# A change to a kernel

A Trainium2 kernel in Tile for eight cores. Each change is traced through the code before it is run; then its result is given, and at the end why.

## The inputs

From the reference program:

~~~python
D_MODEL = 1024
BATCH = 1
SEQ = 512
DEPTH = 1
PLE_DIM = 256
ROPE_THETA = 500000.0
EPS = 1e-6
NEG_INF = -1e30
MIX_WIDTH = D_MODEL
MLA_V_DIM = 64
MLA_NOPE_DIM = 64
MLA_ROPE_DIM = 32
MLA_QK_DIM = MLA_NOPE_DIM + MLA_ROPE_DIM
MLA_WIDTH = MIX_WIDTH // 2
MLA_HEADS = MLA_WIDTH // MLA_V_DIM
MLA_Q_RANK = 3 * D_MODEL // 8
MLA_KV_RANK = 4 * MLA_V_DIM
Q_BLOCK = 128
DIL_HEAD_DIM = 64
DIL_WIDTH = MIX_WIDTH - MLA_WIDTH
DIL_HEADS = DIL_WIDTH // DIL_HEAD_DIM
DIL_ROT_DIM = DIL_HEAD_DIM // 4
DIL_PATTERNS = ((128, 1), (512, 4), (2048, 16))
IN_SPLITS = (MLA_Q_RANK, MLA_KV_RANK, MLA_ROPE_DIM, DIL_WIDTH, DIL_WIDTH, DIL_WIDTH)
IN_WIDTH = sum(IN_SPLITS)
PEER_KEYS = 128
PEER_EXPERTS = PEER_KEYS * PEER_KEYS
PEER_HEADS = 8
PEER_QDIM = 128
PEER_HALF = PEER_QDIM // 2
PEER_TOPK = 16
PEER_CHUNK = 128
kernel_name = "hybrid_mla_dilswa_peer_encoder"
_first_inputs = setup_float32
_narrow_inputs = setup_float32
~~~

The reference program's inputs, by name, type and shape, before any split over the cores:

~~~text
x: bfloat16 [1, 512, 1024]
p: bfloat16 [1, 1, 512, 256]
g_mix: bfloat16 [1, 1024]
w_in: bfloat16 [1, 1024, 2208]
g_cq: bfloat16 [1, 384]
w_uq: bfloat16 [1, 384, 768]
g_ckv: bfloat16 [1, 256]
w_ukv: bfloat16 [1, 256, 1024]
g_out_mla: bfloat16 [1, 512]
g_out_dil: bfloat16 [1, 512]
w_out: bfloat16 [1, 1024, 1024]
g_ffn: bfloat16 [1, 1024]
w_peer_q: bfloat16 [1, 1024, 1024]
peer_keys1: bfloat16 [1, 128, 64]
peer_keys2: bfloat16 [1, 128, 64]
peer_u: bfloat16 [1, 16384, 1024]
peer_v: bfloat16 [1, 16384, 1024]
g_ple: bfloat16 [1, 1024]
w_ple_gate: bfloat16 [1, 1024, 1024]
w_ple_proj: bfloat16 [1, 256, 1024]
g_final: bfloat16 [1024]
~~~

## The kernel

This version passes the check below. Parts that the changes do not touch are left out, as marked.

~~~python
import numpy as np
import ml_dtypes
import concourse.bass as bass
from concourse import mybir
BF = mybir.dt.bfloat16
HF = mybir.dt.float16
F32 = mybir.dt.float32
I32 = mybir.dt.int32
ACT = mybir.ActivationFunctionType
ALU = mybir.AluOpType
AX = mybir.AxisListType
EPS = 1e-6
ALL = ("core_a", "core_b", "hbm")
GROUPS = [list(range(8))]
NEG = -30000.0
def input_shard_spec():
    return {
# ... lines 18 to 23 stand in the diff
    }
def _mult(d):
    d = np.abs(d)
    c = (d <= 64).astype(np.float32)
    c += ((d % 4 == 0) & (d <= 256)).astype(np.float32)
    c += (d % 16 == 0).astype(np.float32)
    return c
def _rope_t(seq, rot):
    inv = 500000.0 ** (-np.arange(0, rot, 2, dtype=np.float32) / rot)
    ang = (np.arange(seq, dtype=np.float32)[:, None] * inv[None, :].astype(np.float32)).T
    c, s = np.cos(ang), np.sin(ang)
    return np.concatenate([c, c], 0), np.concatenate([-s, s], 0)
def kernel(tc, ins, outs):
    nc = tc.nc
    out = outs[0]
    bf = ml_dtypes.bfloat16
    pidx = np.arange(128)
    def pack(parts):
        cols, offs, o = [], {}, 0
        for nm, a in parts:
            a = np.ascontiguousarray(a).view(np.uint16).reshape(128, -1)
            cols.append(a)
# ... lines 46 to 52 stand in the diff
    cm, sm = _rope_t(512, 32)
    cd, sd = _rope_t(512, 16)
    qs = 96.0 ** -0.5
# ... lines 56 to 79 stand in the diff
    ropeo_d = nc.inline_tensor(ropeo.astype(np.float32), name="c_ro")
    x, w_in, out_t = ins["x"], ins["w_in"], out
    order = {mybir.EngineType.PE, mybir.EngineType.Activation, mybir.EngineType.DVE}
    with (tc.sbuf_pool(name="cst", bufs=1) as cp, tc.psum_pool(name="psum", bufs=1) as pp,
          tc.manual_schedule(engines=order)):
        nc.scalar.preload_act_table_set("natural_log_exp_and_others")
        SYNC = mybir.DependencyInfo(mybir.DependencyClass.Sync, mybir.DependencyReason.SCHED_ONLY)
        def ps(shape, dt, tag, name):
# ... lines 88 to 94 stand in the diff
        gcol = cp.tile([128, 37], F32, name="gcol")
        hT = cp.tile([128, 8, 64], F32, name="hT")
        xnT = cp.tile([128, 8, 64], HF, name="xnT")
        pproj = cp.tile([128, 8, 64], F32, name="pproj")
        halves = cp.tile([128, 128], BF, name="halves")
        ones = cp.tile([128, 128], BF, name="ones")
        iotaM = cp.tile([128, 128, 16], BF, name="iotaM")
        iotai = cp.tile([128, 128], I32, name="iotai")
        iotar = cp.tile([128, 16], BF, name="iotar")
        epst = cp.tile([128, 4], F32, name="epst")
        one = cp.tile([128, 1], F32, name="one")
# ... lines 106 to 109 left out
        def a_(nm, dt=BF):
            o0, o1 = offa[nm]
            return cat[:, o0:o1].bitcast(dt) if dt != BF else cat[:, o0:o1]
        def c_(nm, dt=BF):
            o0, o1 = offc[nm]
            return cct[:, o0:o1].bitcast(dt) if dt != BF else cct[:, o0:o1]
# ... lines 116 to 122 left out
        def gb(cols, t):
            return cols.unsqueeze(2).broadcast_to([128, cols.shape[-1], t])
        with tc.sbuf_pool(name="front", bufs=1) as fp:
# ... lines 126 to 131 left out
            wcl = [nc.sync.dma_start(
# ... lines 133 to 143 left out
            G_FFN, G_PLE, G_FIN, G_CQ, G_CKV, G_OUT = 0, 8, 16, 24, 27, 29
            bg = []
            def bload(o, i):
                d = nc.sync.dma_start(out=o, in_=i)
                if len(bg) >= 4:
                    tc.add_manual_dep(d.ins, bg[-4].ins.name, SYNC, reason="few loads in flight")
                bg.append(d)
            def gload(o, nm, p):
                nc.sync.dma_start(out=o, in_=(ins[nm][0, :] if nm != "g_final" else ins[nm][:]).rearrange(
# ... lines 153 to 156 left out
            cbt = fp.tile([128, nb], BF, name="cbt")
            dcs = fp.tile([128, 2, 512], HF, name="dcs")
            rms = fp.tile([96, 2, 512], HF, name="rms")
            nc.gpsimd.memset(dcs[0:64, 0, :], 0.125)
            nc.gpsimd.memset(dcs[64:128, 0, :], 1.0)
            nc.gpsimd.memset(dcs[:, 1, :], 0.0)
# ... lines 163 to 170 stand in the diff
            gload(grow[24:32, 0:64], "g_out_mla", 64)
            gload(grow[24:32, 64:128], "g_out_dil", 64)
            gload(grow[0:8, :], "g_ffn", 128)
            gload(grow[8:16, :], "g_ple", 128)
            gload(grow[16:24, :], "g_final", 128)
            wout = fp.tile([128, 8, 1024], BF, name="wout")
            uns = []
            pu, pv = ins["peer_u"], ins["peer_v"]
            def load_u(e):
                un = cp.tile([128, 1024], BF, tag="un", bufs=6, name=f"un{e}")
                bload(un[:], pu[0, 128 * e:128 * e + 128, :])
                uns.append(un)
            for e in range(6):
                load_u(e)
            for hf in range(2):
                for r4 in range(2):
                    b0 = 512 * hf + 256 * r4
                    bload(wout[64 * hf:64 * hf + 64, 4 * r4:4 * r4 + 4, :],
                          ins["w_out"][0, b0:b0 + 256, :].rearrange("(r p) f -> p r f", p=64))
            kk = cp.tile([128, 128], BF, name="kk")
# ... lines 191 to 199 stand in the diff
                o0, o1 = offb[nm]
                return cbt[:, o0:o1].bitcast(dt) if dt != BF else cbt[:, o0:o1]
            identh, ident = a_("identh", HF), a_("ident")
            nc.vector.memset(ones[:], 1.0)
            nc.vector.memset(halves[:], 0.0)
            nc.vector.memset(halves[0:64, 0:64], 1.0)
# ... lines 206 to 208 left out
            def warm(n):
                w = ps([128, 512], F32, "u", f"warm{len(warmed)}")
                warmed.append(w)
# ... lines 212 to 214 left out
            csend = fp.tile([128, 6, 64], HF, name="csend")
            nc.vector.memset(csend[:, 5, :], 0.0)
            vd = fp.tile([128, 4, 128], HF, name="vd")
            nc.vector.memset(vd[:, :, 0:64], 1.0)
            vm = fp.tile([128, 4, 128], HF, name="vm")
# ... lines 220 to 223 left out
            tp = ps([128, 8, 64], BF, "tr", "tp_xo")
# ... lines 225 to 230 left out
            xg = fp.tile([128, 8, 64], F32, tag="xg", bufs=2, name="xg0")
# ... lines 232 to 237 left out
            for d in wcl[2:]:
                tc.add_manual_dep(d.ins, xodone.ins.name, SYNC, reason="behind the broadcast of x")
            X0 = cp.tile([128, 8, 8, 64], HF, name="X0", tag="XT")
            with tc.collective(replica_groups=GROUPS, shared_outs=[X0[:]], sems=1, stream="x") as cc:
                inc = cc.remote_dma_broadcast_einops(
                    X0[:], xoT[:], remote_sem=cc.sems[0], repeat="R p k f -> S p k R f")
                cc.wait_inc(cc.sems[0], inc, acquire=[X0[:]])
# ... lines 245 to 250 left out
            t1 = b_("t1")
            tbneg = fp.tile([128, 896], BF, name="tbneg")
            nc.vector.tensor_scalar(tbneg[:], t1, 0.0, NEG, ALU.is_equal, ALU.mult)
            osend = fp.tile([128, 512], HF, name="osend")
            class Head:
                pass
            def head(masked, nm):
                hd = Head()
                hd.masked, hd.nm = masked, nm
                hd.PT = fp.tile([128, 4, 4, 128], HF, name="PT" + nm)
                hd.P = {}
                return hd
            def score(hd, i):
                S = ps([128, 512], F32, "mm", f"S{hd.nm}{i}")
                nc.tensor.matmul(S[:], lhsT=hd.q[:, 128 * i:128 * i + 128], rhs=hd.k[:, :], start=True,
                                 stop=not hd.masked)
                if hd.masked:
                    nc.tensor.matmul(S[:], lhsT=ident, rhs=tbneg[:, 128 * (3 - i):128 * (3 - i) + 512],
                                     start=False, stop=True)
                m = fp.tile([128, 1], F32, tag="m", name=f"m{hd.nm}{i}", bufs=4)
                nc.vector.tensor_reduce(m[:], S[:], AX.X, ALU.max, negate=True)
                P = fp.tile([128, 512], HF, tag="P", name=f"P{hd.nm}{i}", bufs=4)
                nc.scalar.activation(P[:], S[:], ACT.Exp, bias=m[:])
                hd.P[i] = P
            def turn(hd, i):
                pt = ps([128, 4, 128], HF, "tr", f"pt{hd.nm}{i}")
                for kt in range(4):
                    nc.tensor.transpose(pt[:, 3 - kt, :], hd.P[i][:, 128 * kt:128 * kt + 128], identh)
                if hd.masked:
                    nc.vector.tensor_tensor(
                        hd.PT[:, :, i, :], pt[:],
# ... lines 282 to 296 stand in the diff
                    nc.tensor.transpose(tpu[:, k, :], uns[e][:, 128 * k:128 * k + 128], ident)
                if act:
                    nc.scalar.copy(uT[:, e, :, :], tpu[:])
                else:
                    nc.vector.tensor_scalar(uT[:, e, :, :].bitcast(I32), tpu[:].bitcast(I32), 0, None, ALU.bitwise_or)
            D, M = head(True, "d"), head(False, "m")
            D.v, M.v = vd, vm
            qkp = ps([128, 512], F32, "mm", "qkp")
# ... lines 305 to 307 left out
            qks = fp.tile([128, 512], HF, name="qks")
            nc.scalar.copy(qks[:], qkp[:])
            vps = ps([128, 4, 64], F32, "mm", "vdps")
            def vproj(i):
                for k in range(8):
                    nc.tensor.matmul(vps[:, i, :], lhsT=X0[:, k, 2 * i:2 * i + 2, :].rearrange("p a b -> p (a b)"),
# ... lines 314 to 320 stand in the diff
            nc.vector.tensor_tensor(rb[:], qkr[:], dcs[:, 1, :], ALU.mult)
            D.q = fp.tile([64, 512], HF, name="qdT")
            D.k = fp.tile([64, 512], HF, name="kdT")
            nc.vector.tensor_tensor(D.k[:], ra[64:128, :], rb[64:128, :], ALU.add)
            nc.vector.tensor_tensor(D.q[:], ra[0:64, :], rb[0:64, :], ALU.add)
            for i in range(1, 4):
                vproj(i)
            nc.scalar.copy(vd[:, :, 64:128], vps[:])
            ct = ps([128, 6, 64], F32, "mm", "ct")
            for c in (5, 0, 1, 2, 3, 4):
                for k in range(8):
                    if c < 5:
                        nc.tensor.matmul(ct[:, c, :], lhsT=wc[:, k, 128 * c:128 * c + 128], rhs=xoT[:, k, :],
                                         start=(k == 0), stop=(k == 7))
# ... lines 335 to 350 stand in the diff
            stat_r(rc[:, 1, :], [(ones[:], sqc[:, k, :]) for k in range(3, 5)], 256, ssc[:, 1, :], "k")
            nc.vector.tensor_tensor(csend[:, 0:3, :], cg[:, 0:3, :], bc(rc[:, 0, :], 3), ALU.mult)
            nc.vector.tensor_tensor(csend[:, 3:5, :], cg[:, 3:5, :], bc(rc[:, 1, :], 2), ALU.mult)
            krp = ps([96, 64], F32, "tr", "krp")
            pmh = b_("pm", HF)
            nc.tensor.matmul(krp[:], lhsT=pmh[64:96, :], rhs=krs[64:96, :], start=True, stop=True)
            kra = fp.tile([96, 128], F32, name="kra")
            nc.vector.tensor_tensor(kra[64:96, 0:64], krs[64:96, :], ropeo_t[64:96, 0:64], ALU.mult)
            nc.vector.tensor_tensor(kra[64:96, 64:128], krp[64:96, :], ropeo_t[64:96, 64:128], ALU.mult)
            nc.vector.tensor_tensor(csend[64:96, 5, :], kra[64:96, 0:64], kra[64:96, 64:128], ALU.add)
            C = fp.tile([128, 6, 8, 64], HF, name="C")
            with tc.collective(replica_groups=GROUPS, shared_outs=[C[:]], sems=1, stream="c") as cc:
# ... lines 363 to 428 stand in the diff
                    orecv[:], osend[:].rearrange("p (s f) -> p s f", s=8), remote_sem=cc.sems[0],
                    rearrange="R p S f -> S p R f")
                cc.wait_inc(cc.sems[0], inc, acquire=[orecv[:]])
            gps2 = ps([128, 32], BF, "u", "gpsb")
# ... lines 433 to 442 stand in the diff
            nc.vector.tensor_tensor(og[:], orecv[:], gb(gcol[:, G_OUT:G_OUT + 8], 64), ALU.mult)
            ro = fp.tile([128, 64], F32, name="ro")
            sso = ps([128, 64], F32, "tr", "sso")
            stat_r(ro[:], [(halves[:], sqo[:, k, :]) for k in range(8)], 512, sso[:], "o")
            mx = fp.tile([128, 8, 64], HF, name="mx")
            nc.vector.tensor_tensor(mx[:], og[:], bc(ro[:], 8), ALU.mult)
            sqh = fp.tile([128, 8, 64], BF, tag="sq", bufs=2, name="sqh")
            hg = fp.tile([128, 8, 64], F32, tag="xg", bufs=2, name="hg")
            ssh = ps([128, 64], F32, "tr", "ssh")
            for n in range(2):
                ch = slice(4 * n, 4 * n + 4)
                hp = ps([128, 4, 64], F32, "mm", f"hp{n}")
# ... lines 455 to 459 left out
                nc.vector.tensor_tensor(hT[:, ch, :], hp[:], xraw[:, ch, :], ALU.add)
                nc.scalar.activation(sqh[:, ch, :], hT[:, ch, :], ACT.Square)
                nc.vector.tensor_tensor(hg[:, ch, :], hT[:, ch, :], gb(gcol[:, G_FFN + 4 * n:G_FFN + 4 * n + 4], 64),
                                        ALU.mult)
            rh = fp.tile([128, 64], F32, name="rh")
            stat_r(rh[:], [(ones[:], sqh[:, k, :]) for k in range(8)], 1024, ssh[:], "h")
            xndone = nc.vector.tensor_tensor(xnT[:], hg[:], bc(rh[:], 8), ALU.mult)
            first_late = len(bg)
            po = cp.tile([64, 256], BF, name="po")
            bload(po[:], ins["p"][0, 0, :, :])
            wpr = cp.tile([128, 2, 1024], BF, name="wpr")
# ... lines 471 to 488 stand in the diff
                ap = ps([128, 512], F32, "mm", f"ap{e}")
                for k in range(8):
                    nc.tensor.matmul(ap[:], lhsT=uT[:, e, k, :], rhs=XT[:, :, k, :], start=(k == 0), stop=(k == 7))
                nc.scalar.activation(A[:, e, :, :, :].rearrange("p j r t -> p r j t"),
                                     ap[:].rearrange("p (r j t) -> p r j t", r=8, j=4), ACT.Gelu)
            Grs, oh = {}, {}
            def onehot(j):
                o1 = qp.tile([128, 128, 16], BF, tag="o1", name=f"o1_{j}", bufs=2)
                o2 = qp.tile([128, 128, 16], BF, tag="o2", name=f"o2_{j}", bufs=2)
                def pb(s):
                    return pix[:, s, 16 * j:16 * j + 16].unsqueeze(1).broadcast_to([128, 128, 16])
                nc.vector.tensor_tensor(o2[:], iotaM[:], pb(1), ALU.is_equal)
                nc.vector.tensor_tensor(o1[:], iotaM[:], pb(0), ALU.is_equal)
                nc.vector.tensor_tensor(o1[:], o1[:], pb(2), ALU.mult)
                oh[j] = (o1, o2)
            def gates(j):
                o1, o2 = oh[j]
                Gs = qp.tile([128, 128, 16], BF, tag="Gs", name=f"Gs{j}", bufs=2)
                for t4 in range(4):
                    gp = ps([128, 4, 128], F32, ("tr", "u")[t4 % 2], f"gp{j}{t4}")
                    for t in range(4):
                        nc.tensor.matmul(gp[:, t, :], lhsT=o2[:, :, 4 * t4 + t], rhs=o1[:, :, 4 * t4 + t],
                                         start=True, stop=True)
                    nc.scalar.copy(Gs[:, :, 4 * t4:4 * t4 + 4].rearrange("p i t -> p t i"), gp[:])
                Gr = qp.tile([128, 8, 16, 16], BF, name=f"Gr{j}")
                with tc.collective(replica_groups=GROUPS, shared_outs=[Gr[:]], sems=1, stream=f"g{j % 2}") as cc:
                    inc = cc.remote_dma_broadcast_einops(
                        Gr[:].rearrange("p r i t -> p r (i t)"), Gs[:].rearrange("p (s i) t -> p s (i t)", s=8),
                        remote_sem=cc.sems[0], rearrange="R p S f -> S p R f")
                    cc.wait_inc(cc.sems[0], inc, acquire=[Gr[:]])
                Grs[j] = Gr
            def weigh(j):
                for e2 in range(2):
                    es = slice(8 * e2, 8 * e2 + 8)
                    nc.vector.tensor_tensor(A[:, es, j, :, :], A[:, es, j, :, :],
                                            Grs[j][:, :, es, :].rearrange("p r e t -> p e r t"), ALU.mult)
            yrs = {}
            ybs = {}
            def second(j, n):
# ... lines 528 to 530 left out
                yp = ps([128, 512], F32, "mm", f"yp{j}{n}")
# ... lines 532 to 539 left out
                with tc.collective(replica_groups=GROUPS, shared_outs=[yr[:]], sems=1, stream=f"y{j % 2}") as cc:
                    inc = cc.remote_dma_broadcast_einops(
                        yr[:], yb[:], remote_sem=cc.sems[0], rearrange="R (S a) f -> S (R a) f")
                    cc.wait_inc(cc.sems[0], inc, acquire=[yr[:]])
                yrs[j] = yr
            sqy = qp.tile([128, 8, 64], BF, name="sqy")
            hgy = qp.tile([128, 8, 64], F32, name="hgy", tag="hgy")
            ry = qp.tile([128, 64], F32, name="ry")
            xpT = qp.tile([128, 8, 64], BF, name="xpT")
            def collect(j):
                js = slice(16 * j, 16 * j + 16)
                yr = yrs[j]
                yt = ps([128, 8, 16], F32, "u", f"yt{j}")
                for c in range(8):
                    nc.tensor.matmul(yt[:, c, :], lhsT=yr[:, 128 * c:128 * c + 128], rhs=c_("sel"), start=True, stop=True)
                nc.vector.tensor_tensor(hT[:, :, js], yt[:], hT[:, :, js], ALU.add)
                nc.vector.tensor_tensor(sqy[:, :, js], hT[:, :, js], hT[:, :, js], ALU.mult)
                nc.vector.tensor_tensor(hgy[:, :, js], hT[:, :, js], gb(gcol[:, G_PLE:G_PLE + 8], 16), ALU.mult)
            def finish_(j):
                js = slice(16 * j, 16 * j + 16)
# ... lines 560 to 602 stand in the diff
                    src = senc[:, b, 128 * s:128 * s + 128]
                    t2 = qp.tile([128, 128], F32, tag="t2", name=f"t2_{b}{s}", bufs=2)
                    nc.vector.max(out=vv[:, b, s, 0:8], in_=src)
                    nc.vector.match_replace(out=t2[:], in_to_replace=vv[:, b, s, 0:8], in_values=src, imm_value=-3e38)
                    nc.vector.max(out=vv[:, b, s, 8:16], in_=t2[:])
            idi = qp.tile([128, 2, 4, 16], I32, name="idi")
            idb = qp.tile([128, 2, 4, 16], BF, name="idb")
# ... lines 610 to 612 left out
            cand = qp.tile([128, 4, NCAND], F32, name="cand")
            o = 0
            for a, n1, n2 in blocks:
                nc.vector.tensor_tensor(
                    cand[:, :, o:o + n1 * n2].rearrange("p b (r c) -> p b r c", r=n1),
                    vv[:, :, 0, a:a + n1].unsqueeze(3).broadcast_to([128, 4, n1, n2]),
                    vv[:, :, 1, 0:n2].unsqueeze(2).broadcast_to([128, 4, n1, n2]), ALU.add)
                o += n1 * n2
            nc.vector.scalar_tensor_tensor(
                cand[:].bitcast(I32), cand[:].bitcast(I32), -256,
                c_("code", I32).unsqueeze(1).broadcast_to([128, 4, NCAND]), ALU.bitwise_and, ALU.bitwise_or)
            tops = qp.tile([128, 4, 16], F32, name="tops")
            for b in range(4):
                t3 = qp.tile([128, NCAND], F32, tag="t3", name=f"t3_{b}", bufs=2)
# ... lines 627 to 629 left out
            ge = qp.tile([128, 4, 16], F32, name="ge")
            nc.vector.tensor_tensor(ge[:], tops[:], tops[:, :, 0:1].broadcast_to([128, 4, 16]), ALU.subtract)
            rki = qp.tile([128, 2, 64], I32, name="rki")
            rkb = qp.tile([128, 2, 64], BF, name="rkb")
            topf = tops[:].bitcast(I32).rearrange("p b k -> p (b k)")
# ... lines 635 to 641 stand in the diff
            for s in range(2):
                e4 = eq[:, 64 * s:64 * s + 64, :].rearrange("p (b k) r -> p b k r", b=4)
                nc.vector.tensor_tensor(
                    e4, e4, idb[:, s, :, :].unsqueeze(2).broadcast_to([128, 4, 16, 16]), ALU.mult)
            val = qp.tile([128, 3, 64], BF, name="val")
            for w in (8, 4, 2):
                nc.vector.tensor_tensor(eq[:, :, 0:w], eq[:, :, 0:w], eq[:, :, w:2 * w], ALU.add)
            nc.vector.tensor_tensor(val[:, 0:2, :].rearrange("p s k -> p (s k)"), eq[:, :, 0], eq[:, :, 1], ALU.add)
            nc.scalar.activation(ge[:], ge[:], ACT.Exp)
            gs = qp.tile([128, 4], F32, name="gs")
            nc.vector.tensor_reduce(gs[:], ge[:], AX.X, ALU.add)
            nc.vector.reciprocal(gs[:], gs[:])
# ... lines 654 to 705 stand in the diff
            sqf = qp.tile([128, 8, 64], BF, name="sqf")
            hgf = qp.tile([128, 8, 64], F32, name="hgf", tag="hgy")
            for n in range(2):
                ch = slice(4 * n, 4 * n + 4)
                gp2 = ps([128, 4, 64], F32, "mm", f"gate{n}")
                for c in range(4):
                    d0 = 128 * (4 * n + c)
                    for k in range(8):
                        nc.tensor.matmul(gp2[:, c, :], lhsT=wpl[:, k, d0:d0 + 128], rhs=xpT[:, k, :],
                                         start=(k == 0), stop=(k == 7))
                nc.vector.tensor_scalar(gt[:, ch, :], gp2[:], -43.0, None, ALU.max)
                nc.scalar.activation(gt[:, ch, :], gt[:, ch, :], ACT.Exp, scale=-1.0)
                nc.scalar.activation(gt[:, ch, :], gt[:, ch, :], ACT.Ln, bias=one[:])
                nc.scalar.activation(gt[:, ch, :], gt[:, ch, :], ACT.Exp, scale=-1.0)
                nc.vector.tensor_tensor(gt[:, ch, :], pproj[:, ch, :], gt[:, ch, :], ALU.mult)
                nc.vector.tensor_tensor(hT[:, ch, :], hT[:, ch, :], gt[:, ch, :], ALU.add)
                nc.scalar.activation(sqf[:, ch, :], hT[:, ch, :], ACT.Square)
# ... lines 723 to 728 left out
            for n in range(2):
# ... lines 730 to 732 left out
                tpo = ps([64, 512], BF, "tr", f"tpo{n}")
                for c in range(4):
                    nc.tensor.transpose(tpo[:, 128 * c:128 * c + 128], ob[:, c, :], ident)
                of = qp.tile([64, 512], BF, name=f"of{n}")
                nc.scalar.copy(of[:], tpo[:])
                ofull = ofs[:, n, :, :]
                with tc.collective(replica_groups=GROUPS, shared_outs=[ofull], sems=1, stream=f"y{n}") as cc:
                    inc = cc.remote_dma_broadcast_einops(
                        ofull, of[:], remote_sem=cc.sems[0], repeat="R p f -> S p R f")
                    cc.wait_inc(cc.sems[0], inc, acquire=[ofull])
                nc.sync.dma_start(out=out_t[0, :, 512 * n:512 * n + 512].rearrange("(r p) f -> p r f", p=64),
                                  in_=ofull)
~~~

## The check

Each version is built for the chip and then run in the instruction-level simulator with its race detector on. The run must end, and the outputs must be finite and agree with the reference within bounds. A version can fail by a data race, a semaphore race, a deadlock, NaN or inf, wrong values, a read of memory that it has not written, or a refusal by the build. The simulator fills memory that was never written with NaN and refuses most reads of bytes that still belong to an earlier tile. Tile gives a tile its slot at its first write; tiles of one tag take their slots in the order in which the code first writes them, while other ready work may be reordered; a deadlock over slots is found when the kernel is built.

## Change 1, to the kernel above

~~~diff
--- before.py
+++ after.py
@@ -18,6 +18,7 @@
         "x": (None, ALL, None),
         "w_uq": (None, None, ALL),
         "w_ukv": (None, None, ALL),
+        "w_peer_q": (None, None, ALL),
         "peer_u": (None, ALL, None),
         "peer_v": (None, ALL, None),
         "p": (None, None, ALL, None),
@@ -46,7 +47,14 @@
             offs[nm] = (o, o + a.shape[1])
             o += a.shape[1]
         return np.concatenate(cols, 1).view(bf), offs, o
-    ca, offa, na = pack([("identh", np.eye(128, dtype=np.float16)), ("ident", np.eye(128, dtype=bf))])
+    pm = np.zeros((128, 96), np.float16)
+    pd = np.zeros((128, 128), np.float16)
+    for j in range(32):
+        pm[64 + (j + 16) % 32, 64 + j] = 1
+    for b0 in (0, 64):
+        for j in range(16):
+            pd[b0 + (j + 8) % 16, b0 + j] = 1
+    ca, offa, na = pack([("identh", np.eye(128, dtype=np.float16)), ("ident", np.eye(128, dtype=bf)), ("pd", pd)])
     ca_d = nc.inline_tensor(ca, name="c_a")
     dd = np.arange(7)
     tb = _mult(128 * (dd[None, :, None] - 3) + pidx[None, None, :] - pidx[:, None, None])
@@ -56,24 +64,15 @@
     rm_d = nc.inline_tensor(np.concatenate([cm * qs, sm * qs], 1).astype(np.float16), name="c_rm")
     rd = np.concatenate([cd, sd], 1)
     rd_d = nc.inline_tensor(np.stack([rd * 0.125, rd]).astype(np.float16), name="c_rd")
-    pm = np.zeros((128, 96), np.float16)
-    pd = np.zeros((128, 128), np.float16)
-    for j in range(32):
-        pm[64 + (j + 16) % 32, 64 + j] = 1
-    for b0 in (0, 64):
-        for j in range(16):
-            pd[b0 + (j + 8) % 16, b0 + j] = 1
     cb, offb, nb = pack([
-        ("pd", pd), ("pm", pm), ("t1", tb.astype(bf))])
+        ("pm", pm), ("t1", tb.astype(bf))])
     cb_d = nc.inline_tensor(cb, name="c_b")
-    i2 = (pidx[:, None] % 64 == np.arange(64)[None, :]).astype(bf)
-    hmask = np.repeat((pidx[:, None] // 64 == np.arange(2)[None, :]).astype(np.float32)[:, :, None], 64, 2).astype(bf)
     blocks = [(0, 1, 16), (1, 1, 8), (2, 2, 5), (4, 4, 3), (8, 8, 1)]
     code = np.concatenate(
         [((a + np.arange(n1))[:, None] * 16 + np.arange(n2)[None, :]).ravel() for a, n1, n2 in blocks])
     NCAND = code.size
     sel = (pidx[:, None] % 16 == np.arange(16)[None, :]).astype(bf)
-    cc_, offc, ncol = pack([("i2", i2), ("hmask", hmask), ("code", np.tile(code.astype(np.int32), (128, 1))),
+    cc_, offc, ncol = pack([("code", np.tile(code.astype(np.int32), (128, 1))),
                             ("sel", sel)])
     cc_d = nc.inline_tensor(cc_, name="c_c")
     ropeo = np.stack([np.concatenate([cm[:, 64 * c:64 * c + 64], sm[:, 64 * c:64 * c + 64]], 1) for c in range(8)])
@@ -88,7 +87,8 @@
             return pp.tile(shape, dt, tag=tag, bufs={"mm": 4, "tr": 2, "u": 2}[tag], name=name)
         uT = cp.tile([128, 16, 8, 128], BF, name="uT")
         vsb = cp.tile([128, 16, 1024], BF, name="vsb")
-        wq = cp.tile([128, 8, 1024], BF, name="wq", tag="wq")
+        wq = cp.tile([128, 8, 128], BF, name="wq")
+        wpl = cp.tile([128, 8, 1024], BF, name="wpl")
         cat = cp.tile([128, na], BF, name="cat")
         cct = cp.tile([128, ncol], BF, name="cct")
         gmix = cp.tile([128, 8], F32, name="gmix")
@@ -163,8 +163,13 @@
             nc.sync.dma_start(out=dcs[0:16, :, :].rearrange("p a c -> p (a c)"), in_=rd_d[0, :, :])
             nc.sync.dma_start(out=dcs[64:80, :, :].rearrange("p a c -> p (a c)"), in_=rd_d[1, :, :])
             bload(cbt[:], cb_d[:, :])
+            wcl.append(bg[-1])
             wuq = fp.tile([128, 3, 96], BF, name="wuq")
             bload(wuq[:], ins["w_uq"][0, :, :].rearrange("(k p) c -> p k c", p=128))
+            wur = fp.tile([128, 3, 96], BF, name="wur")
+            nc.gpsimd.memset(wur[:, :, 0:64], 0.0)
+            nc.gpsimd.tensor_copy(wur[:, :, 64:80], wuq[:, :, 80:96])
+            nc.gpsimd.tensor_copy(wur[:, :, 80:96], wuq[:, :, 64:80])
             wukv = fp.tile([128, 2, 128], BF, name="wukv")
             bload(wukv[:], ins["w_ukv"][0, :, :].rearrange("(k p) c -> p k c", p=128))
             nc.sync.dma_start(out=rms[64:96, :, :].rearrange("p a c -> p (a c)"), in_=rm_d[:, :])
@@ -191,9 +196,7 @@
             bload(kk[:, 0:64], ins["peer_keys1"][0, :, :])
             bload(kk[:, 64:128], ins["peer_keys2"][0, :, :])
             bload(cct[:], cc_d[:, :])
-            for q in range(4):
-                bload(wq[:, 2 * q:2 * q + 2, :],
-                      ins["w_peer_q"][0, 256 * q:256 * q + 256, :].rearrange("(k p) c -> p k c", p=128))
+            bload(wq[:], ins["w_peer_q"][0, :, :].rearrange("(k p) c -> p k c", p=128))
             for e in range(6, 16):
                 load_u(e)
             def b_(nm, dt=BF):
@@ -282,15 +285,18 @@
                         t1[:, 128 * i:128 * i + 512].rearrange("p (a b) -> p a b", a=4), ALU.mult)
                 else:
                     nc.vector.tensor_copy(hd.PT[:, :, i, :], pt[:])
-            def pv_(hd, osl, dsl):
-                O = ps([128, 512], F32, "mm", "O" + hd.nm)
+            def gather(hd):
+                hd.O = ps([128, 512], F32, "mm", "O" + hd.nm)
                 for kt in range(4):
-                    nc.tensor.matmul(O[:], lhsT=hd.v[:, kt, :], rhs=hd.PT[:, 3 - kt, :, :].rearrange("p a b -> p (a b)"),
+                    nc.tensor.matmul(hd.O[:], lhsT=hd.v[:, kt, :],
+                                     rhs=hd.PT[:, 3 - kt, :, :].rearrange("p a b -> p (a b)"),
                                      start=(kt == 0), stop=(kt == 3))
-                rec = fp.tile([128, 512], F32, tag="rec", name="rec" + hd.nm, bufs=1)
-                nc.scalar.activation(rec[osl, :], O[dsl, :], ACT.Ln)
-                nc.scalar.activation(rec[osl, :], rec[osl, :], ACT.Exp, scale=-1.0)
-                nc.vector.tensor_tensor(osend[osl, :], O[osl, :], rec[osl, :], ALU.mult)
+            def denom(hd, osl, dsl):
+                hd.rec = fp.tile([128, 512], F32, name="rec" + hd.nm, tag="r" + hd.nm)
+                nc.scalar.activation(hd.rec[osl, :], hd.O[dsl, :], ACT.Ln)
+                nc.scalar.activation(hd.rec[osl, :], hd.rec[osl, :], ACT.Exp, scale=-1.0)
+            def settle(hd, osl):
+                nc.vector.tensor_tensor(osend[osl, :], hd.O[osl, :], hd.rec[osl, :], ALU.mult)
             def turn_u(e, act=False):
                 tpu = ps([128, 8, 128], BF, "u", f"tpu{e}")
                 for k in range(8):
@@ -314,7 +320,7 @@
                                      rhs=wd[:, k, 128:192], start=(k == 0), stop=(k == 7))
             vproj(0)
             qkr = ps([128, 512], F32, "mm", "qkr")
-            nc.tensor.matmul(qkr[:], lhsT=b_("pd", HF), rhs=qks[:], start=True, stop=True)
+            nc.tensor.matmul(qkr[:], lhsT=a_("pd", HF), rhs=qks[:], start=True, stop=True)
             ra = fp.tile([128, 512], HF, tag="ra", name="ra_d")
             rb = fp.tile([128, 512], HF, tag="rb", name="rb_d")
             nc.vector.tensor_tensor(ra[:], qks[:], dcs[:, 0, :], ALU.mult)
@@ -335,16 +341,47 @@
                     else:
                         nc.tensor.matmul(ct[0:96, c, :], lhsT=wc[:, k, 576:672], rhs=xoT[:, k, :],
                                          start=(k == 0), stop=(k == 7))
+            def mla_qk():
+                qmp = ps([96, 512], F32, "mm", "qmp")
+                qmr = ps([96, 512], F32, "mm", "qmr")
+                for w, o in ((wuq, qmp), (wur, qmr)):
+                    for k in range(3):
+                        nc.tensor.matmul(o[:], lhsT=w[:, k, :], rhs=C[:, k, :, :].rearrange("p a b -> p (a b)"),
+                                         start=(k == 0), stop=(k == 2))
+                M.q = fp.tile([96, 512], HF, name="qmT")
+                M.k = fp.tile([96, 512], HF, name="kmT")
+                nc.scalar.mul(M.q[0:64, :], qmp[0:64, :], 96.0 ** -0.5)
+                ram = fp.tile([128, 512], F32, name="ra_m", tag="rm")
+                rbm = fp.tile([128, 512], F32, name="rb_m", tag="rd")
+                nc.vector.tensor_tensor(ram[64:96, :], qmp[64:96, :], rms[64:96, 0, :], ALU.mult)
+                nc.vector.tensor_tensor(rbm[64:96, :], qmr[64:96, :], rms[64:96, 1, :], ALU.mult)
+                kps = ps([64, 512], F32, "mm", "kps")
+                for k in range(2):
+                    nc.tensor.matmul(kps[:], lhsT=wukv[:, k, 0:64],
+                                     rhs=C[:, 3 + k, :, :].rearrange("p a b -> p (a b)"), start=(k == 0), stop=(k == 1))
+                nc.gpsimd.tensor_copy(M.k[64:96, :].rearrange("p (a b) -> p a b", a=8), C[64:96, 5, :, :])
+                nc.scalar.copy(M.k[0:64, :], kps[:])
+                nc.vector.tensor_tensor(M.q[64:96, :], ram[64:96, :], rbm[64:96, :], ALU.add)
+            def mla_v():
+                vpm = ps([128, 4, 64], F32, "mm", "vmps")
+                for i in range(4):
+                    for k in range(2):
+                        nc.tensor.matmul(vpm[:, i, :],
+                                         lhsT=C[:, 3 + k, 2 * i:2 * i + 2, :].rearrange("p a b -> p (a b)"),
+                                         rhs=wukv[:, k, 64:128], start=(k == 0), stop=(k == 1))
+                nc.scalar.copy(vm[:, :, 0:64], vpm[:])
+            sqc = fp.tile([128, 5, 64], BF, name="sqc")
+            nc.scalar.activation(sqc[:], ct[:, 0:5, :], ACT.Square)
+            krs = fp.tile([96, 64], HF, name="krs")
+            nc.scalar.copy(krs[64:96, :], ct[64:96, 5, :])
+            lo, hi = slice(0, 64), slice(64, 128)
+            score(D, 0)
             gpc = ps([128, 37], BF, "u", "gpsc")
             nc.tensor.transpose(gpc[:, 0:5], growc[:], ident[0:5, 0:5])
             for o0, o1, n in ((24, 27, 384), (27, 29, 256)):
                 nc.vector.tensor_scalar(gcol[:, o0:o1], gpc[:, o0 - 24:o1 - 24], float(n) ** 0.5, None, ALU.mult)
-            sqc = fp.tile([128, 5, 64], BF, name="sqc")
-            nc.scalar.activation(sqc[:], ct[:, 0:5, :], ACT.Square)
-            krs = fp.tile([96, 64], HF, name="krs")
-            nc.scalar.copy(krs[64:96, :], ct[64:96, 5, :])
-            cg = fp.tile([128, 5, 64], F32, name="cg")
-            nc.vector.tensor_tensor(cg[:], ct[:, 0:5, :], gb(gcol[:, G_CQ:G_CQ + 5], 64), ALU.mult)
+            cg = fp.tile([128, 8, 64], F32, tag="xg", bufs=2, name="cg")
+            nc.vector.tensor_tensor(cg[:, 0:5, :], ct[:, 0:5, :], gb(gcol[:, G_CQ:G_CQ + 5], 64), ALU.mult)
             rc = fp.tile([128, 2, 64], F32, name="rc")
             ssc = ps([128, 2, 64], F32, "u", "ssc")
             stat_r(rc[:, 0, :], [(ones[:], sqc[:, k, :]) for k in range(3)], 384, ssc[:, 0, :], "q")
@@ -363,66 +400,33 @@
                 inc = cc.remote_dma_broadcast_einops(
                     C[:], csend[:], remote_sem=cc.sems[0], repeat="R p k f -> S p k R f")
                 cc.wait_inc(cc.sems[0], inc, acquire=[C[:]])
-            def mla_q():
-                qmp = ps([96, 512], F32, "mm", "qmp")
-                for k in range(3):
-                    nc.tensor.matmul(qmp[:], lhsT=wuq[:, k, :], rhs=C[:, k, :, :].rearrange("p a b -> p (a b)"),
-                                     start=(k == 0), stop=(k == 2))
-                qms = fp.tile([96, 512], HF, name="qms")
-                nc.scalar.copy(qms[:], qmp[:])
-                return qms
-            def mla_k():
-                kps = ps([64, 512], F32, "mm", "kps")
-                for k in range(2):
-                    nc.tensor.matmul(kps[:], lhsT=wukv[:, k, 0:64],
-                                     rhs=C[:, 3 + k, :, :].rearrange("p a b -> p (a b)"), start=(k == 0), stop=(k == 1))
-                M.k = fp.tile([96, 512], HF, name="kmT")
-                nc.vector.tensor_copy(M.k[64:96, :].rearrange("p (a b) -> p a b", a=8), C[64:96, 5, :, :])
-                nc.scalar.copy(M.k[0:64, :], kps[:])
-            def mla_rope(qms):
-                qmr = ps([96, 512], F32, "mm", "qmr")
-                nc.tensor.matmul(qmr[:], lhsT=pmh[64:96, :], rhs=qms[64:96, :], start=True, stop=True)
-                ram = fp.tile([128, 512], F32, tag="rec", name="ra_m", bufs=1)
-                rbm = fp.tile([96, 512], F32, name="rb_m")
-                M.q = fp.tile([96, 512], HF, name="qmT")
-                nc.vector.tensor_tensor(ram[64:96, :], qms[64:96, :], rms[64:96, 0, :], ALU.mult)
-                nc.vector.tensor_scalar(M.q[0:64, :], qms[0:64, :], 96.0 ** -0.5, None, ALU.mult)
-                nc.vector.tensor_tensor(rbm[64:96, :], qmr[64:96, :], rms[64:96, 1, :], ALU.mult)
-                nc.vector.tensor_tensor(M.q[64:96, :], ram[64:96, :], rbm[64:96, :], ALU.add)
-            def mla_v():
-                vpm = ps([128, 4, 64], F32, "mm", "vmps")
-                for i in range(4):
-                    for k in range(2):
-                        nc.tensor.matmul(vpm[:, i, :],
-                                         lhsT=C[:, 3 + k, 2 * i:2 * i + 2, :].rearrange("p a b -> p (a b)"),
-                                         rhs=wukv[:, k, 64:128], start=(k == 0), stop=(k == 1))
-                nc.scalar.copy(vm[:, :, 0:64], vpm[:])
-            for i in range(3):
-                score(D, i)
+            score(D, 1)
+            score(D, 2)
             turn(D, 0)
             score(D, 3)
+            turn_u(0, True)
             turn(D, 1)
-            turn_u(0, True)
-            qms = mla_q()
+            turn_u(1, True)
             turn(D, 2)
-            mla_k()
-            mla_rope(qms)
+            mla_qk()
             turn(D, 3)
             mla_v()
+            turn_u(2)
             score(M, 0)
             score(M, 1)
-            pv_(D, slice(64, 128), slice(0, 64))
             score(M, 2)
+            gather(D)
             turn(M, 0)
-            turn_u(1)
             score(M, 3)
             turn(M, 1)
-            turn_u(2)
+            denom(D, hi, lo)
+            turn_u(3)
             turn(M, 2)
-            turn_u(3)
+            settle(D, hi)
             turn(M, 3)
-            turn_u(4, True)
-            pv_(M, slice(0, 64), slice(64, 128))
+            gather(M)
+            denom(M, lo, hi)
+            settle(M, lo)
             orecv = fp.tile([128, 8, 64], HF, name="orecv")
             with tc.collective(replica_groups=GROUPS, shared_outs=[orecv[:]], sems=1, stream="o") as cc:
                 inc = cc.remote_dma_broadcast_einops(
@@ -433,10 +437,16 @@
             nc.tensor.transpose(gps2[:], grow[:], ident[0:32, 0:32])
             for o0, o1, p0, n in ((0, 24, 0, 1024), (29, 37, 24, 512)):
                 nc.vector.tensor_scalar(gcol[:, o0:o1], gps2[:, p0:p0 + o1 - o0], float(n) ** 0.5, None, ALU.mult)
-            turn_u(5)
-            turn_u(6, True)
+            turn_u(4)
+            turn_u(5, True)
+            turn_u(6)
             turn_u(7)
-            turn_u(8, True)
+            kblk = cp.tile([128, 256], BF, name="kblk")
+            nc.vector.memset(kblk[:], 0.0)
+            tpkk = ps([128, 128], BF, "u", "tpkk")
+            nc.tensor.transpose(tpkk[:], kk[:], ident)
+            nc.vector.tensor_copy(kblk[0:64, 0:128], tpkk[0:64, :])
+            nc.vector.tensor_copy(kblk[64:128, 128:256], tpkk[64:128, :])
             sqo = fp.tile([128, 8, 64], BF, tag="sq", bufs=2, name="sqo")
             nc.vector.tensor_tensor(sqo[:], orecv[:], orecv[:], ALU.mult)
             og = fp.tile([128, 8, 64], F32, tag="xg", bufs=2, name="og")
@@ -471,18 +481,16 @@
             bload(wpr[:], ins["w_ple_proj"][0, :, :].rearrange("(k p) c -> p k c", p=128))
             for e in range(0, 16, 2):
                 bload(vsb[:, e:e + 2, :], pv[0, 128 * e:128 * e + 256, :].rearrange("(e p) d -> p e d", p=128))
-            tc.add_manual_dep(bg[first_late].ins, xndone.ins.name, SYNC, reason="behind the broadcast of h")
+            for q in range(4):
+                bload(wpl[:, 2 * q:2 * q + 2, :],
+                      ins["w_ple_gate"][0, 256 * q:256 * q + 256, :].rearrange("(k p) c -> p k c", p=128))
+            for d in bg[first_late:]:
+                tc.add_manual_dep(d.ins, xndone.ins.name, SYNC, reason="behind the broadcast of h")
             XT = cp.tile([128, 8, 8, 64], HF, name="XT", tag="XT")
             with tc.collective(replica_groups=GROUPS, shared_outs=[XT[:]], sems=1, stream="x") as cc:
                 inc = cc.remote_dma_broadcast_einops(
                     XT[:], xnT[:], remote_sem=cc.sems[0], repeat="R p k f -> S p R k f")
                 cc.wait_inc(cc.sems[0], inc, acquire=[XT[:]])
-            kblk = cp.tile([128, 256], BF, name="kblk")
-            nc.gpsimd.memset(kblk[:], 0.0)
-            tpkk = ps([128, 128], BF, "u", "tpkk")
-            nc.tensor.transpose(tpkk[:], kk[:], ident)
-            nc.vector.tensor_copy(kblk[0:64, 0:128], tpkk[0:64, :])
-            nc.vector.tensor_copy(kblk[64:128, 128:256], tpkk[64:128, :])
         with tc.sbuf_pool(name="peer", bufs=1, reuse_waits="tile") as qp:
             A = qp.tile([128, 16, 4, 8, 16], BF, name="A", tag="A")
             def first(e):
@@ -560,43 +568,28 @@
                 ssy = ps([128, 16], F32, "u", f"ssy{j}")
                 stat_r(ry[:, js], [(ones[:], sqy[:, k, js]) for k in range(8)], 1024, ssy[:], f"y{j}")
                 nc.vector.tensor_tensor(xpT[:, :, js], hgy[:, :, js], bc(ry[:, js], 8), ALU.mult)
-            qps = ps([128, 8, 64], F32, "tr", "qps")
-            for hh in range(8):
-                for k in range(8):
-                    nc.tensor.matmul(qps[:, hh, :], lhsT=wq[:, k, 128 * hh:128 * hh + 128], rhs=xnT[:, k, :],
-                                     start=(k == 0), stop=(k == 7))
-            qsb = qp.tile([128, 8, 64], HF, name="qsb")
+            nc.scalar.preload_act_table_set("gelu_and_others")
+            for e in range(8, 16):
+                turn_u(e, e % 3 == 1)
+            qps = ps([128, 512], F32, "mm", "qps")
+            for k in range(8):
+                nc.tensor.matmul(qps[:], lhsT=wq[:, k, :], rhs=XT[:, :, k, :], start=(k == 0), stop=(k == 7))
+            qsb = qp.tile([128, 512], HF, name="qsb")
             nc.vector.tensor_copy(qsb[:], qps[:])
+            first(0)
             senc = qp.tile([128, 4, 256], F32, name="senc")
             for b2 in range(2):
                 sps = ps([128, 2, 256], F32, "tr", f"sps{b2}")
                 for bb in range(2):
                     b = 2 * b2 + bb
-                    nc.tensor.matmul(sps[:, bb, :],
-                                     lhsT=qsb[:, 2 * b:2 * b + 2, :].rearrange("p a t -> p (a t)"),
-                                     rhs=kblk[:], start=True, stop=True)
+                    nc.tensor.matmul(sps[:, bb, :], lhsT=qsb[:, 128 * b:128 * b + 128], rhs=kblk[:],
+                                     start=True, stop=True)
                 nc.vector.scalar_tensor_tensor(
                     senc[:, 2 * b2:2 * b2 + 2, :].bitcast(I32).rearrange("p b (s k) -> p (b s) k", s=2),
                     sps[:].bitcast(I32).rearrange("p b (s k) -> p (b s) k", s=2), -128,
                     iotai[:].unsqueeze(1).broadcast_to([128, 4, 128]), ALU.bitwise_and, ALU.bitwise_or)
-            wpl = cp.tile([128, 8, 1024], BF, name="wpl", tag="wq")
-            for q in range(4):
-                bload(wpl[:, 2 * q:2 * q + 2, :],
-                      ins["w_ple_gate"][0, 256 * q:256 * q + 256, :].rearrange("(k p) c -> p k c", p=128))
-            turn_u(9, True)
-            first(0)
-            turn_u(10, True)
-            first(1)
-            turn_u(11, True)
-            first(2)
-            turn_u(12, True)
-            first(3)
-            turn_u(13, True)
-            first(4)
-            turn_u(14, True)
-            first(5)
-            turn_u(15, True)
-            first(6)
+            for e in range(1, 7):
+                first(e)
             vv = qp.tile([128, 4, 2, 16], F32, name="vv")
             for b in range(4):
                 for s in range(2):
@@ -635,7 +628,7 @@
             nc.vector.tensor_scalar(rki[:, 0, :], topf, 4, 15, ALU.arith_shift_right, ALU.bitwise_and)
             nc.vector.tensor_scalar(rki[:, 1, :], topf, 15, None, ALU.bitwise_and)
             nc.vector.tensor_copy(rkb[:], rki[:])
-            eq = qp.tile([128, 128, 16], BF, name="eq")
+            eq = qp.tile([128, 128, 16], BF, name="eq", tag="Gs", bufs=2)
             nc.vector.tensor_tensor(
                 eq[:], rkb[:].rearrange("p s k -> p (s k)").unsqueeze(2).broadcast_to([128, 128, 16]),
                 iotar[:].unsqueeze(1).broadcast_to([128, 128, 16]), ALU.is_equal)
@@ -654,52 +647,59 @@
             nc.vector.tensor_tensor(val[:, 2, :].rearrange("p (b k) -> p b k", b=4), ge[:],
                                     gs[:].unsqueeze(2).broadcast_to([128, 4, 16]), ALU.mult)
             first(7)
-            lt = qp.tile([128, 3, 2, 64], BF, name="lt")
-            for s in range(3):
-                nc.vector.tensor_tensor(lt[:, s, :, :], val[:, s, :].unsqueeze(1).broadcast_to([128, 2, 64]),
-                                        c_("hmask").rearrange("p (a b) -> p a b", a=2), ALU.mult)
-            pps = ps([128, 3, 64], F32, "tr", "pps")
-            for s in range(3):
-                nc.tensor.matmul(pps[:, s, :], lhsT=lt[:, s, :, :].rearrange("p a b -> p (a b)"), rhs=c_("i2"),
-                                 start=True, stop=True)
+            vt = [ps([16, 2 - q, 512], BF, ("tr", "u")[q], f"vt{q}") for q in range(2)]
+            for b in range(4):
+                for q in range(3):
+                    nc.tensor.transpose(vt[q // 2][:, q % 2, 128 * b:128 * b + 128], val[:, q, 16 * b:16 * b + 16], ident)
+            vsend = qp.tile([16, 8, 3, 64], BF, name="vsend")
+            for q in range(2):
+                nc.vector.tensor_copy(vsend[:, :, 2 * q:2 * q + 2 - q, :].rearrange("p r s t -> p s r t"),
+                                      vt[q][:].rearrange("p s (r t) -> p s r t", r=8))
             pix = qp.tile([128, 3, 64], BF, name="pix")
-            nc.vector.tensor_copy(pix[:], pps[:])
+            with tc.collective(replica_groups=GROUPS, shared_outs=[pix[:]], sems=1, stream="o") as cc:
+                inc = cc.remote_dma_broadcast_einops(
+                    pix[:].rearrange("p s t -> p (s t)"), vsend[:].rearrange("p r s t -> p r (s t)"),
+                    remote_sem=cc.sems[0], rearrange="R k S f -> S (R k) f")
+                cc.wait_inc(cc.sems[0], inc, acquire=[pix[:]])
             first(8)
-            onehot(0)
-            onehot(1)
             first(9)
-            gates(0)
-            onehot(2)
-            first(10)
-            first(11)
-            gates(1)
-            onehot(3)
-            first(12)
             tp = ps([128, 2, 64], BF, "u", "tp_p")
             for k in range(2):
                 nc.tensor.transpose(tp[:, k, :], po[:, 128 * k:128 * k + 128], ident[0:64, 0:64])
             pT = cp.tile([128, 2, 64], BF, name="pT")
             nc.scalar.copy(pT[:], tp[:])
+            onehot(0)
+            onehot(1)
+            first(10)
             pj = ps([128, 8, 64], F32, "u", "pj")
             for c in range(8):
                 for k in range(2):
                     nc.tensor.matmul(pj[:, c, :], lhsT=wpr[:, k, 128 * c:128 * c + 128], rhs=pT[:, k, :],
                                      start=(k == 0), stop=(k == 1))
             nc.scalar.copy(pproj[:], pj[:])
+            gates(0)
+            onehot(2)
+            first(11)
+            first(12)
+            gates(1)
+            onehot(3)
             first(13)
+            first(14)
             gates(2)
-            first(14)
             first(15)
             gates(3)
             nc.scalar.preload_act_table_set("natural_log_exp_and_others")
+            weigh(0)
+            weigh(1)
             for j in range(4):
-                weigh(j)
                 second(j, 0)
                 if j:
                     collect(j - 1)
                 second(j, 1)
                 if j:
                     finish_(j - 1)
+                if j + 2 < 4:
+                    weigh(j + 2)
             collect(3)
             finish_(3)
             gt = qp.tile([128, 8, 64], F32, name="gt")
~~~

### Trace

1. The diff, in order.
 - Spec: `w_peer_q` becomes `(None, None, ALL)`, 128 columns per core.
 - `pd` moves from `cb` into `ca`; `i2` and `hmask` leave `cc_`.
 - `wq` shrinks to `[128, 8, 128]`; `wpl` gets its own tile in `cp`.
 - The `cbt` load joins `wcl`; new `wur` on GpSimd; one `wq` load.
 - `pv_` splits into `gather`, `denom`, `settle`; tags `rd`, `rm`.
 - `mla_qk` replaces `mla_q`, `mla_k`, `mla_rope`; `cg` takes tag `xg`.
 - Attention and `turn_u` are reordered; `kblk` moves up with its memset on VectorE.
 - Late loads all wait on `xndone`; `wpl` is loaded there.
 - The query is computed for one head over 512 tokens; `eq` takes tag `Gs`; the selection goes through `vt`, `vsend` and a collective on stream `o` into `pix`.
 - `first`, `gates`, `pj` and `weigh` are reordered.

2. Packing. `ca` is now 128+128+128 columns; `na` sizes `cat`, and `a_("pd", HF)` reads by `offa`. `qkr` uses that name. `pm` is 96 columns and `t1` is 7·128 = 896, so `nb` = 992 and the `t1` slices reach 384+512 = 896. `code` starts at column 0 with 54·2 = 108 columns, so its I32 bitcast is aligned. The printed uses of `i2` and `hmask` are removed with them.

3. Does adding `cbt` to `wcl` make a cycle? `for d in wcl[2:]` makes it wait on `xodone`. `bload` makes the fourth later load wait on it too: wuq, wukv and un0 do not wait on `cbt`, un1 does. A cycle needs something before `xodone` that reads `cbt`, un1 or later. The printed first reader of `cbt` is `t1 = b_("t1")`, after the x collective. The steps that make `xodone` are left out, but their printed tiles include `tp`, `xg` and `xoT`, none loaded through that chain. Even if the SP queue holds wuq behind `cbt`, and GpSimd then waits for wuq to form `wur`, no printed line before `xodone` needs `wur`. No cycle appears.

4. Is `wur` the right permutation? `pm[64 + (j+16)%32, 64+j] = 1` gives output 64+j the input row 64+(j+16)%32. `wur` columns 64:80 come from `wuq` 80:96 and columns 80:96 from 64:80, which agrees at j=0 (80) and j=16 (64). Columns 0:64 are memset, so all of `lhsT=w[:, k, :]` is written. Both copies are SBUF to SBUF, legal on GpSimd.

5. `mla_qk`. ScalarE scales `qmp[0:64]` into M.q; VectorE takes `qmp[64:96]` times `rms`, whose constants already carry `qs`. Do the two engines collide in that bank? They read quadrants 0-1 and quadrant 2; the Trainium skill on PSUM says different quadrants of one bank run clean. Each VectorE multiply has one PSUM input. GpSimd copies `C[64:96, 5]` into M.k, never PSUM. M.k rows 0:64 come from `kps`. All 96 rows of M.q and M.k are written before `score(M, 0)`.

6. Tags `rd` and `rm`, one buffer each. `rbm` is tag `rd`, `recd` is `"r" + "d"`, the same slot; `ram` and `recm` share `rm`. Can `recd` wait on a later instruction? `rbm` is last read by the add into `M.q[64:96]`, inside `mla_qk`, before `denom(D, hi, lo)`. `ram` has the same last reader, before `denom(M, lo, hi)`. Closed.

7. `mm` slots, four banks, in first-write order: qkp, vdps, qkr, ct, SD0, SD1, SD2, SD3, qmp, qmr, kps, vmps, SM0, SM1, SM2, Od, SM3, Om. SD0 takes qkp's slot, read by `qks`. SD3 may take the slot of `ct`, whose last reader `cg` stands before it. SM0 needs qmp, whose readers are in `mla_qk`. SM3 takes SM0's slot, already reduced and exponentiated. Om takes SM1's slot. Od lives until `settle(D, hi)`, before `gather(M)`. No tile needs a read that comes later in order.

8. `P` has four buffers. The ScalarE write of Pm0 needs `turn(D, 0)`, Pm3 needs `turn(D, 3)`; both precede. `xg` has two: xg0, cg, og, hg. `og` takes xg0's slot, `hg` takes cg's, last read by the `csend` multiplies. `cg` is written on 0:5 and read on 0:3 and 3:5.

9. Normalisation. `vd[:, :, 0:64]` is ones, so O rows 0:64 of D hold the sums; `denom(D, hi, lo)` reads them into rec rows 64:128, and `settle(D, hi)` multiplies the same rows. M mirrors this with `vpm` copied into `vm[:, :, 0:64]`. The old call arguments match.

10. `un` slots. `turn_u` runs for 0,1,2,3,4,5,6,7 in front and 8..15 in the peer part, once each. Load un14 needs `turn_u(8)`, now after the hidden state. Does anything before `turn_u(8)` wait on a load behind un14? Wout, kk, cct and wq are loaded before un6. po waits on un12, which needs `turn_u(6)`; wpr waits on un13, which needs `turn_u(7)`; the first vsb load waits on un14. Their readers, `tp_p`, `pj` and `second`, all come after. `xndone` needs none of them. No cycle. `kblk` uses `kk`, loaded by then, and its memset precedes its two copies on VectorE.

11. Space. `cp` changes by −14336+16384 for wq and wpl, +256 for cat, −384 for cct: +1920 bytes. The peer pool changes by −768 (lt), +3072 (vsend), −4096 (eq): −1792. Net +128 bytes there. The front pool changes by +576 −1024 −1280 −256 and falls. The whole total cannot be formed, since `yb`, `yr` and `ofs` are left out; the growth is small.

12. Query. `qps[:]` is `[128, 512]` F32, one bank, with XT as moving operand in order (r, t), so column = 64r+t. Block b covers tokens 128b to 128b+127. wq is written by its single load. `senc` then has tokens on partitions and b as token block, with one head per core; 8 cores × 16 picks replace 8 heads × 16.

13. `vt`. Transposing `val[:, q, 16b:16b+16]` gives `[16, 128]`, at even 2-byte columns 128b. vt0 is `[16, 2, 512]` BF = 2048 bytes, exactly a bank; vt1 holds q=2. q=0,1 go to `vt[0][:, q]`, q=2 to `vt[1][:, 0]`. Copies: slices 0:2 and 2:3. All three slots of `vsend` are filled. The Trainium skill on PSUM places every pair of 2-byte transpose elements correctly at unit step with aligned even runs, which holds.

14. Collective for `pix`. `"R k S f -> S (R k) f"`: vsend's r is S, so core S receives tokens 64S..64S+63, with partition 16R+k: 128 rows, 192 columns. `gates` contracts over all partitions, so the order of (head, k) is free provided index and weight share a row, which they do. Stream `o` was used for `orecv`; its `wait_inc` with acquire precedes, and `og` needs the result long before `vsend`. Could a fast core's second increments meet the first wait? To send `vsend` a core needs XT, which needs `xnT` from every core, each computed after that core's `orecv` arrived. So every core is past its first wait. Closed.

15. `eq` in tag `Gs`: order eq, Gs0, Gs1. Gs1 takes eq's slot, last read when `val` is formed. `u` order: vt1, tp_p, pj, gp01; each is read just after its writes and before the second successor.

16. `weigh`. 0 and 1 run before the loop; 2 at j=0 and 3 at j=1, so `second(2, 0)` and `second(3, 0)` follow theirs. `first` runs for 0..15 once each before `weigh(0)`, and each `weigh` touches only its own j of A.

17. Weighing. No order cycle, unwritten read or index error appears. The riskiest new access is the remote write into `pix` on a reused stream. Left-out lines and a tight, unsummed SBUF total remain as small risks. The forecast is a pass.

Verdict before the run: it passes the check (chance of passing: 82 in 100).

### Result

The version passed the check.

## Why change 1 passed

A near version read memory that it had not written, or went out of bounds:

~~~text
concourse.bass_interp.WorkerFailure: Worker process crashed during simulation: 1 (exit code 1), 2 (exit code 1), 3 (exit code 1), 4 (exit code 1), 5 (exit code 1), 6 (exit code 1), 7 (exit code 1), 8 (exit code 1)
Worker 1 raised RuntimeError: Attempt to read data for sbuf tensor gcol_110 (id: 13) accessed memory that's uninitialized
(The other workers' errors are in this exception's `raised`, and on stderr.)
~~~

From that version to this one:

~~~diff
--- before.py
+++ after.py
@@ -375,6 +375,4 @@
             krs = fp.tile([96, 64], HF, name="krs")
             nc.scalar.copy(krs[64:96, :], ct[64:96, 5, :])
-            cg = fp.tile([128, 8, 64], F32, tag="xg", bufs=2, name="cg")
-            nc.vector.tensor_tensor(cg[:, 0:5, :], ct[:, 0:5, :], gb(gcol[:, G_CQ:G_CQ + 5], 64), ALU.mult)
             lo, hi = slice(0, 64), slice(64, 128)
             score(D, 0)
@@ -383,4 +381,6 @@
             for o0, o1, n in ((24, 27, 384), (27, 29, 256)):
                 nc.vector.tensor_scalar(gcol[:, o0:o1], gpc[:, o0 - 24:o1 - 24], float(n) ** 0.5, None, ALU.mult)
+            cg = fp.tile([128, 8, 64], F32, tag="xg", bufs=2, name="cg")
+            nc.vector.tensor_tensor(cg[:, 0:5, :], ct[:, 0:5, :], gb(gcol[:, G_CQ:G_CQ + 5], 64), ALU.mult)
             rc = fp.tile([128, 2, 64], F32, name="rc")
             ssc = ps([128, 2, 64], F32, "u", "ssc")
~~~

The place that could most easily have broken is the first use of `gcol[:, 24:29]` on VectorE. Change 1 moves `score(D, 0)` ahead of the gain transpose and rewrites `cg`. `cg` multiplies `ct[:, 0:5, :]` by `gcol[:, G_CQ:G_CQ + 5]`, that is columns 24 to 28. The only printed writers of those columns before it are `nc.vector.tensor_scalar(gcol[:, o0:o1], gpc[:, ...` for (24, 27) and (27, 29), and in this version they stand just before `cg`. Together they cover all five columns.

In the near version the `cg` multiply stands above `score(D, 0)` and above that loop. Tile derives a read's dependency from writes already traced, so a later write cannot feed an earlier read, and `manual_schedule` names VectorE among its ordered engines. The message names the tensor: `gcol_110` "accessed memory that's uninitialized". The deciding rule, that a VectorE instruction such as this multiply may not read never-written bytes, comes from the check's statement and the message. The other gains, columns 0 to 23 and 29 to 36, are written from `gps2` before `og` and `hg` read them.

On a chip. No chip run of this version is shown, and a pass in the simulator leaves that open.

The trace in hindsight. The forecast was right, but no step tested the order of the `gcol` writes against `cg`. Step 8 checks only `cg`'s slot and extent, and step 17 names `pix` as the riskiest access.

The sums of step 11 recount correctly: `qsb` keeps 1024 bytes, and −768+3072−4096 is −1792.

Step 3 rests partly on left-out lines, and step 11 leaves the SBUF total unformed; the pass settles both for the build and the simulator. The stream reuse of step 14 is settled there too. Steps 7, 10 and 15 recount correctly, and the pass shows no slot deadlock.

To carry over. When a change moves a block that fills a small constant tile, such as per-column gains, find each read of those columns and check that its writer stands earlier in the code, besides checking slots and banks.
